# A change to a kernel

A Trainium2 kernel in raw Bass. Each change is traced through the code before it is run; then its result is given, and at the end why.

## The inputs

From the reference program:

~~~python
D_MODEL = 1024
BATCH = 1
SEQ = 512
DEPTH = 1
CHUNK = 64
POOL_GROUPS = 4
POOL_WINDOWS = (2, 4, 8, 16)
POOL_WIDTH = D_MODEL // 2
POOL_GROUP_DIM = POOL_WIDTH // POOL_GROUPS
SB_HEAD_DIM = 64
SB_HEADS = D_MODEL // 128
SB_WIDTH = SB_HEADS * SB_HEAD_DIM
SB_BLOCK = 128
MEM_LEN = 256
X_HEADS = 4
X_HEAD_DIM = D_MODEL // 16
X_WIDTH = X_HEADS * X_HEAD_DIM
N_BRANCHES = 3
D_FF = -(-8 * D_MODEL // (3 * 256)) * 256
RMS_EPS = 1e-6
IN_WIDTH = POOL_WIDTH + 3 * SB_WIDTH + X_WIDTH + N_BRANCHES * D_MODEL
DEPTH_2 = 2
N_MIXERS = 2
N_HGRN_LAYERS = (DEPTH_2 + 1) // 2
N_MLA_LAYERS = DEPTH_2 // 2
HGRN_EXPAND = 128
HGRN_HEADS = D_MODEL // HGRN_EXPAND
HGRN_VDIM = D_MODEL // HGRN_HEADS
HGRN_CHUNK = 64
MLA_HEADS = D_MODEL // 128
MLA_NOPE = 128
MLA_ROPE = 64
MLA_QK_HEAD = MLA_NOPE + MLA_ROPE
MLA_V_HEAD = 128
MLA_Q_LORA = D_MODEL // 4
MLA_KV_LORA = D_MODEL // 4
ROPE_THETA = 10000.0
Q_BLOCK = 128
D_FF_2 = 2816
FFN_CONV = 3
_drawn_inputs = setup_inputs
def setup_inputs(seed=0):
    out = dict(first_inputs(seed))
    for name, value in second_inputs(seed + 1).items():
        if name != "x":
            out[name + "_2"] = value
    return out
def setup_inputs(seed=0):
    import zlib
    import numpy as np
    out = dict(_drawn_inputs(seed))
    spreads = {}
    factors = {'pool_scale': 3.601,
     'norm_mem': 8.0,
     'norm_mix_post': 3.002,
     'norm_ffn_pre': 2.834,
     'norm_ffn_post': 4.221,
     'norm_mix_2': 5.392,
     'norm_ffn_2': 4.335,
     'hgrn_out_norm_2': 7.423,
     'mla_q_a_norm_2': 8.0,
     'mla_kv_a_norm_2': 8.0,
     'mla_q_norm_2': 8.0,
     'mla_k_norm_2': 8.0,
     'ffn_conv_b_2': 8.0}
    for name, (base, spread) in spreads.items():
        noise = np.random.default_rng([zlib.crc32(name.encode()), seed]).standard_normal(out[name].shape)
        drawn = base * np.exp(spread * noise) if base else spread * noise
        out[name] = __import__('jax').numpy.asarray(drawn.astype(out[name].dtype))
    for name, factor in factors.items():
        out[name] = (out[name] * factor).astype(out[name].dtype)
    return out
~~~

## The kernel

This version passes the check below. Parts that the changes do not touch are left out, as marked.

~~~python
from contextlib import ExitStack
import numpy as np
import concourse.bass as bass
from concourse import mybir
P = 128
S = 512
D = 1024
KD = D // P
M = 256
FF = 2816
NFF = FF // P
GROUPS = (12, NFF - 12)
# ... lines 13 to 52 left out
    def mark(self, *event):
        self.n += 1
        assert self.table.setdefault(event, self.n) == self.n, event
        return self.sem, 1
    def at(self, *event):
        return self.sem, self.table[event] if self.counted else 0
class NoInstruction:
    def then_inc(self, sem, by):
        return self
# ... lines 62 to 71 left out
    def wait_ge(self, sem, value):
        if self.real and self.met.get(id(sem), 0) < value:
            self.met[id(sem)] = value
            self.op.wait_ge(sem, value)
# ... lines 76 to 79 left out
class Memory:
    def __init__(self, nc, ctx):
# ... lines 82 to 87 left out
        self.nh = sb("normed_high", KD * TILE, F32R)
        self.nl = sb("normed_low", KD * TILE, F32R)
# ... lines 90 to 99 left out
        self.a_bank = ctx.enter_context(nc.psum_tensor("ps_attend", [P, 4 * 512], F32))
        self.T = Signal(sem("s_tensor_done"))
        self.A = Signal(sem("s_scalar_done"))
        self.V = Signal(sem("s_vector_done"))
# ... lines 104 to 106 left out
        self.s_lo = sem("s_weights_low")
# ... lines 108 to 120 left out
    def gb(self, b, w=512, off=0):
        return self.g_bank[:, b * 512 + off:b * 512 + off + w]
    def ab(self, b, w=512, off=0):
        return self.a_bank[:, b * 512 + off:b * 512 + off + w]
    def bank(self, b, w=512):
# ... lines 126 to 152 left out
def unit_of(m, *event):
    return m.U.table[event] - 1
def high_to(m, s, u):
    while s.unit <= min(u, m.n_units - 1):
        high(m, s)
# ... lines 158 to 170 left out
def pe_tile(m, t, event, out, xh, xl, quarters=range(4)):
    base = take_unit(m, t)
    w = TILE
    for q in quarters:
        pairs = [(kb, xh[:, kb * w:(kb + 1) * w], xl[:, kb * w:(kb + 1) * w]) for kb in (2 * q, 2 * q + 1)]
        ins = products(m, t, out, base, pairs, start=q == 0, stop=q == 3)
        if q == 3:
            ins.then_inc(*m.U.mark(*event))
            t.unit += 1
# ... lines 180 to 189 left out
def pe_wide(m, t, kb, events, xh, xl, bank=None, half=()):
    bank = bank or m.gb
# ... lines 192 to 235 left out
def residual_tile(m, j):
    sl = slice(j * TILE, (j + 1) * TILE)
    return m.h[:, sl], m.nh[:, sl], m.nl[:, sl]
def low_done(m, stage, j, half):
    return (m.G if stage == "hgrn" and j >= GPSIMD_LOWS else m.V).at(*piece_event(stage, "low", j, half))
def pe_norm_start(m, t, stage, events):
    if stage == "hgrn":
        t.wait_ge(*m.A.at("ffn0out", "rstd", 1))
    for kb, half in pieces(stage):
# ... lines 245 to 247 left out
        pe_wide(m, t, kb, events, m.nh, m.nl, half=half)
# ... lines 249 to 252 left out
    elif stage != "ffn0":
# ... lines 254 to 267 left out
def act_norm_start(m, s, stage, first):
    first = unit_of(m, *first)
# ... lines 270 to 276 left out
def dve_scaled(m, v, dst, ps, scale=1.0):
    if scale == 1.0:
        return v.op.tensor_tensor(dst, ps, m.rstd[:, 0:dst.shape[1]], ALU.mult)
    return v.op.scalar_tensor_tensor(out=dst, in0=ps, scalar=scale, in1=m.rstd[:, 0:dst.shape[1]], op0=ALU.mult,
                                     op1=ALU.mult)
def pe_keep_busy(m, t, bank, widths):
    for w in widths:
        t.op.matmul(bank[:, 0:w], m.col("ones", 0, P), m.col("levels", 0, w), start=True, stop=True)
# ... lines 285 to 425 left out
    bank = pool_bank(g)
# ... lines 427 to 433 left out
    s.op.activation(dst, m.gb(pool_bank(g)), ACT.Identity, scale=m.col("pool_scale", g))\
# ... lines 435 to 443 left out
def dve_pool(m, v, g, between):
# ... lines 445 to 449 left out
    elif g:
        v.wait_ge(*m.T.at("in", "total"))
    dve_scaled(m, v, p, m.gb(pool_bank(g))).then_inc(*m.V.mark("pool", "token", g))
# ... lines 453 to 470 left out
def pe_cross(m, t):
    keys, vals, xq, prob, pt = cross_tiles(m)
    def tile(tb, half):
        bank = pool_bank(tb + 1)
# ... lines 475 to 479 left out
        pe_tile(m, t, event, m.gb(bank), m.nh, m.nl, (2 * half, 2 * half + 1))
# ... lines 481 to 492 left out
    for tb in range(TB):
# ... lines 494 to 499 left out
        else:
            t.wait_ge(*m.A.at("pool", "scaled", 1))
            pe_tile(m, t, ("stick", "k", 0), m.gb(3), m.nh, m.nl, (0,))
# ... lines 503 to 507 left out
    pe_tile(m, t, ("stick", "k", 0), m.gb(3), m.nh, m.nl, (1,))
# ... lines 509 to 518 left out
    pe_tile(m, t, ("stick", "k", 0), m.gb(3), m.nh, m.nl, (2, 3))
    pe_pool(m, t, TB - 1)
    for u in range(2):
        base = take_unit(m, t)
        for k in range(4):
# ... lines 524 to 527 left out
            elif k > 1:
# ... lines 529 to 535 left out
def act_cross(m, s):
# ... lines 537 to 545 left out
    for tb in range(TB):
# ... lines 547 to 553 left out
        if tb:
            probs(tb - 1)
            high_to(m, s, unit_of(m, "pool", tb) + SLOTS)
            act_pool(m, s, tb - 1)
    probs(TB - 1)
    high_to(m, s, unit_of(m, "stick", "q", 0) + SLOTS)
# ... lines 560 to 564 left out
    for u in range(2):
        if u:
            high_to(m, s, unit_of(m, "stick", "k", 0) + SLOTS)
# ... lines 568 to 575 left out
def dve_cross(m, v):
# ... lines 577 to 580 left out
    for j in range(2):
        v.wait_ge(*m.U.at("cross", "q", j))
        dve_scaled(m, v, xq[:, j * TILE:(j + 1) * TILE], m.gb(j)).then_inc(*m.V.mark("cross", "q", j))
# ... lines 584 to 700 left out
def pe_stick_pooled(m, t, i):
    base = take_unit(m, t)
    for half in range(2):
# ... lines 704 to 706 left out
        elif i:
# ... lines 708 to 715 left out
def pe_stick(m, t, i):
    vt = stick_tiles(m)[2]
    for n, name in enumerate(("q", "k", "v")):
        if i:
            t.wait_ge(*(m.V.at("stick", "pooled", i - 1, 0) if n == 2 else m.V.at("stick", f"gate{2 * n}", i - 1, 1)))
        elif n == 2:
# ... lines 722 to 724 left out
        pe_tile(m, t, ("stick", name, i), stick_bank(m, n, i), m.nh, m.nl)
# ... lines 726 to 732 left out
    pe_tile(m, t, ("stick", "gate0", i, 0), m.gb(0), m.nh, m.nl)
    pe_tile(m, t, ("stick", "gate2", i, 0), m.gb(1), m.nh, m.nl)
    pe_stick_suffix(m, t, i, 0)
    t.wait_ge(*m.V.at("stick", "gate0", i, 0))
    pe_tile(m, t, ("stick", "gate0", i, 1), m.gb(0), m.nh, m.nl)
    pe_stick_scores(m, t, i, 1)
    t.wait_ge(*m.V.at("stick", "gate2", i, 0))
    pe_tile(m, t, ("stick", "gate2", i, 1), m.gb(1), m.nh, m.nl)
# ... lines 741 to 764 left out
def act_stick(m, s, i):
    vtok = stick_tiles(m)[3]
    keep = [m.rstd2, m.ss[:, :]]
    first = unit_of(m, "stick", "v", i) - 2
# ... lines 769 to 807 left out
def dve_stick(m, v, i):
# ... lines 809 to 819 left out
    def gate0(half):
        v.wait_ge(*m.U.at("stick", "gate0", i, half))
        dve_scaled(m, v, keep[half], m.gb(0)).then_inc(*m.V.mark("stick", "gate0", i, half))
    def gate2(half):
        v.wait_ge(*m.U.at("stick", "gate2", i, half))
        dve_scaled(m, v, m.sq_tile(half), m.gb(1)).then_inc(*m.V.mark("stick", "gate2", i, half))
        v.wait_ge(*m.A.at("stick", "gate2", i, half))
        v.wait_ge(*m.A.at("cross", "kept", 7))
        v.op.tensor_tensor(y(half), y(half), m.sq_tile(half), ALU.mult).then_inc(*m.V.mark("stick", "gated", i, half))
# ... lines 829 to 835 left out
    for n, (name, dst) in enumerate((("q", q), ("k", k), ("v", vt))):
# ... lines 837 to 840 left out
        dve_scaled(m, v, dst, stick_bank(m, n, i), 0.125 if n == 0 else 1.0).then_inc(*m.V.mark("stick", name, i))
# ... lines 842 to 856 left out
def pe_merge(m, t):
    for j in range(0, KD, 2):
        for n in range(2):
            t.wait_ge(*(m.V.at("merge", "gate", j - 2 + n) if j else m.V.at("stick", "gate0" if n == 0 else "gate2", 3, 1)))
            pe_tile(m, t, ("merge", "gate", j + n), m.gb(n), m.nh, m.nl)
# ... lines 862 to 865 left out
        for n in range(2):
            t.wait_ge(*(m.V.at("merge", "gated", j - 2 + n) if j else m.V.at("stick", "pooled", 3, n)))
# ... lines 868 to 884 left out
def dve_merge(m, v):
    for j in range(0, KD, 2):
        for n in range(2):
# ... lines 888 to 890 left out
            dve_scaled(m, v, m.sq_tile(n), m.gb(n)).then_inc(*m.V.mark("merge", "gate", j + n))
            if j == 0 and n == 0:
                dve_stick_low_out(m, v, 3)
        for n in range(2):
# ... lines 895 to 897 left out
            v.op.tensor_tensor(m.sq_tile(n), m.sq_tile(n), m.gb(2 + n), ALU.mult)\
                .then_inc(*m.V.mark("merge", "gated", j + n))
            v.wait_ge(*m.V.at("merge", "gated", j + n))
# ... lines 901 to 907 left out
def pe_project_mix(m, t):
# ... lines 909 to 912 left out
    for j in range(WIDE, KD - 1):
        t.wait_ge(*(m.V.at("merge", "gate", 2 + j) if 3 < j < 6 else m.V.at("merge", "gated", 7 if j == 3 else 6)))
        pe_tile(m, t, ("mixed", j), mixed_bank(m, j), hi, lo)
# ... lines 916 to 955 left out
def act_project_mix(m, s):
    first = unit_of(m, "mixed", 0)
# ... lines 958 to 978 left out
    return m.bank(j) if stage == "hgrn" and j >= WIDE else m.big_tile(j)
def act_post_norm(m, s, before, stage, gain):
    late = fourth_unit(m, stage)
    for n, (j, half) in enumerate(pieces(stage)):
# ... lines 983 to 993 left out
        elif half != (0,) and j < 3:
# ... lines 995 to 1048 left out
def fourth_unit(m, stage):
    return unit_of(m, *(("ffn0", "up", 0, 0, 0) if stage == "ffn0" else ("hgrn", "f", 0))) + WIDE
def units_by_vector(m):
    return (fourth_unit(m, "ffn0"), fourth_unit(m, "hgrn") - 1, unit_of(m, "mla", "values", 1, TB - 1),
            unit_of(m, "ffn2", "projected", 2))
# ... lines 1054 to 1070 left out
def pe_down_bank_free(m, t, n, g, b):
# ... lines 1072 to 1074 left out
    elif n:
        t.wait_ge(*m.V.at(stage, "low", g, count - 2 + (b - 4) // 2))
    elif g:
# ... lines 1078 to 1080 left out
def pe_ffn(m, t, n):
    stage = f"ffn{n}"
    pe_norm_start(m, t, stage, [(stage, "up", 0, k // 2, k % 2) for k in range(WIDE)])
    for g, count in enumerate(GROUPS):
        for idx in range(count):
            for half in range(2):
# ... lines 1087 to 1091 left out
                elif idx > 1:
                    t.wait_ge(*m.V.at(stage, "scaled", g, 0 if idx == 4 and n == 0 and g == 0 else idx - 2, half))
                elif g and n == 0:
                    t.wait_ge(*m.A.at(stage, "kept", 0, b))
                elif g:
                    t.wait_ge(*m.V.at(stage, "residual", 0, b))
                out = ffn_bank(m, n, g, idx, half)
                if n == 0 and g == 0 and (idx, half) == (2, 0):
                    pe_tile(m, t, (stage, "up", g, idx, half), out, m.nh, m.nl, (0, 1, 2))
                    pe_norm_total(m, t, stage)
                    pe_tile(m, t, (stage, "up", g, idx, half), out, m.nh, m.nl, (3,))
                else:
                    pe_tile(m, t, (stage, "up", g, idx, half), out, m.nh, m.nl)
# ... lines 1105 to 1139 left out
def act_ffn(m, s, n):
# ... lines 1141 to 1145 left out
    for g, count in enumerate(GROUPS):
        s.tables(SILU)
        for idx in range(count):
            for half in range(2):
                y, c = ffn_y(m, n, idx, half), 22 * half + tile0 + idx
                s.wait_ge(*m.V.at(stage, "scaled", g, idx, half))
                if n:
                    if idx > 1:
                        s.wait_ge(*(m.V.at(stage, "low", g, idx - 2) if half else m.A.at(stage, "silu", g, idx - 2)))
                    elif g:
# ... lines 1156 to 1158 left out
                high_to(m, s, unit_of(m, stage, "up", g, idx, half) + SLOTS)
# ... lines 1160 to 1169 left out
        last = unit_of(m, stage, "out", g, KD - 1)
        if n == 1 and g == 0:
            high_to(m, s, last - 3)
            act_rope(m, s)
        high_to(m, s, last + (SLOTS - 1 if n else SLOTS - 2))
        for j in range(KD):
# ... lines 1176 to 1178 left out
            elif n == 0 and j < KD - 1:
                s.wait_ge(*m.V.at(stage, "kept", g, j))
                act_square(m, s, stage + "out", j, branch_tile(m, "hgrn", j))
            elif n == 0:
# ... lines 1183 to 1187 left out
            elif n == 1 and g:
# ... lines 1189 to 1195 left out
def dve_ffn(m, v, n):
# ... lines 1197 to 1201 left out
    for g, count in enumerate(GROUPS):
        for idx in range(count):
# ... lines 1204 to 1206 left out
            for half in range(2):
                y, u, c = ffn_y(m, n, idx, half), m.sq_tile(half), 22 * half + tile0 + idx
                v.wait_ge(*m.U.at(stage, "up", g, idx, half))
                dve_scaled(m, v, u if n else y, ffn_bank(m, n, g, idx, half))\
# ... lines 1211 to 1227 left out
        for j in range(KD):
            f, (h, _, _) = m.big_tile(j), residual_tile(m, j)
            if n == 0 and g:
                out = branch_tile(m, "hgrn", j)
# ... lines 1232 to 1239 left out
            elif n == 1 and g:
                dve_residual(m, v, "mla", j, m.bank(j), ffn_out(m, stage, g, j), "g_mix2_1")
            elif n:
# ... lines 1243 to 1257 left out
def pe_post_ffn(m, t):
    t.wait_ge(*m.V.at("ffn0", "kept", 1, 1))
    pe_keep_busy(m, t, m.gb(1), (512, 256))
    pe_half_total(m, t, "ffn0out", 0)
    pe_keep_busy(m, t, m.gb(1), (128,))
    pe_half_total(m, t, "ffn0out", 1)
    pe_keep_busy(m, t, m.gb(1), (512, 512, 256))
# ... lines 1265 to 1272 left out
def pe_fourth_tile(m, t, stage, tile, quarters):
    begun = quarters[0] > 0
    base = take_unit(m, t, 0 if begun else WIDE)
    pairs = [(kb, m.high_tile(tile + kb), m.high_tile(tile + 8 + kb)) for q in quarters for kb in (2 * q, 2 * q + 1)]
# ... lines 1277 to 1280 left out
def pe_project_out(m, t, stage, rest):
    for j in range(WIDE + 1, KD):
        t.wait_ge(*m.V.at(stage, "residual", j - 4))
        pe_tile(m, t, (stage, "projected", j), m.gb(j % 4), *rest)
    for j in (4, 5, 6):
        t.wait_ge(*m.V.at(stage, "residual", j))
def act_project_out(m, s, stage, gain):
    first = unit_of(m, stage, "projected", 0)
# ... lines 1289 to 1297 left out
    raw = m.col("hgrn_lb", 0, 8)
    v.op.tensor_tensor(m.small[:, 24:32], raw, raw, ALU.subtract).then_inc(*m.V.mark("bounds", "raw"))
def dve_lower_bounds(m, v):
    lb, e, oml = m.small[:, 16:24], m.small[:, 24:32], m.small[:, 32:40]
    v.wait_ge(*m.A.at("bounds", "exp"))
    v.op.reciprocal(lb, e).then_inc(*m.V.mark("bounds", "part"))
    v.wait_ge(*m.V.at("bounds", "part"))
    v.op.tensor_tensor(e, e, lb, ALU.mult).then_inc(*m.V.mark("bounds", "share"))
    v.wait_ge(*m.V.at("bounds", "share"))
    v.op.tensor_tensor(lb, e, e, ALU.subtract).then_inc(*m.V.mark("bounds", "low"))
    v.wait_ge(*m.V.at("bounds", "low"))
    v.op.tensor_scalar(oml, lb, -1.0, 1.0, ALU.mult, ALU.add).then_inc(*m.V.mark("bounds"))
def act_lower_bounds(m, s):
    e = m.small[:, 24:32]
    s.wait_ge(*m.V.at("bounds", "raw"))
    s.op.activation(e, e, ACT.Exp).then_inc(*m.A.mark("bounds", "exp"))
class Head:
    def __init__(self, m, i=0):
        t, n = m.big_tile, i % 2
        self.key, self.qs, self.pair = t(2 * n), t(2 * n + 1), t(2 * n, 2)
        self.cum, self.next_cum = t(4 + n), t(5 - n)
        self.sg, self.vt, self.vtok, self.diag, self.eg, self.kb, self.tmp, self.o, self.qf = (t(k) for k in range(6, 15))
        self.cross = m.big[:, 15 * TILE:15 * TILE + 768]
        self.k0, self.q3 = (m.big[:, 16 * TILE + 256 + n * P:16 * TILE + 256 + (n + 1) * P] for n in range(2))
        places = [t(17), m.sq_tile(0), m.sq_tile(1), m.col("w_mix", 0, S)]
        self.xs = [places[(len(LEVELS) * i + n) % 4] for n in range(len(LEVELS))]
def level_before(i, n, back):
    k = len(LEVELS) * i + n - back
    return divmod(k, len(LEVELS)) if k >= 0 else None
def blocks(ap):
    return ap.rearrange("p (c t) -> p c t", c=TB)
def segments(ap, w):
    return ap.rearrange("p (n a w) -> p n a w", a=2, w=w)
def halves(ap, w):
    a = segments(ap, w)
    return a[:, :, 0, :], a[:, :, 1, :]
def left_and_right(pair, w):
    return bass.AP(pair.tensor, pair.offset, [list(pair.ap[0]), [2 * w, S // (2 * w)], [TILE + w, 2], [1, w]])
def level_bank(n):
    return 0 if n % 2 else 3
def out_bank(m, i):
# ... lines 1339 to 1344 stand in the diff
    bank = out_bank(m, i)
    if i < KD - 1:
        t.wait_ge(*m.V.at("hgrn", "q", i + 1))
    t.wait_ge(*m.A.at("hgrn", "vtok", i))
    t.wait_ge(*m.A.at("hgrn", "cross", i))
    t.wait_ge(*m.V.at("hgrn", "kept", i, LAST))
    for c in range(TB):
        t.op.matmul(bank[:, c * P:(c + 1) * P], x.vtok[:, c * P:(c + 1) * P], x.diag[:, c * P:(c + 1) * P], start=c == 0,
                    stop=False, skip_group_check=True)
    for c, a, b in ((0, 0, 384), (1, 384, 640), (2, 640, 768)):
        ins = t.op.matmul(bank[:, (c + 1) * P:(c + 1) * P + b - a], x.vtok[:, c * P:(c + 1) * P], x.cross[:, a:b], start=False,
                          stop=c == 2, skip_group_check=True)
    ins.then_inc(*m.T.mark("hgrn", "out", i))
def head_squares(m):
    return m.high_tile(16), m.high_tile(17), m.high_tile(18)[:, 0:P]
def pe_finish(m, t, i):
    hi, lo, ones = head_squares(m)
    if i:
        t.wait_ge(*m.A.at("hgrn", "cross", i))
    if i == KD - 1:
        t.wait_ge(*m.A.at("hgrn", "head_square", i))
        pe_sum_over_partitions(m, t, ("hgrn", "total", i), m.ab(1), m.ss[:, :])
    else:
        t.wait_ge(*m.A.at("hgrn", "ones"))
        t.wait_ge(*m.V.at("hgrn", "square_low", i))
        pe_split_sum(m, t, ("hgrn", "total", i), m.ab(1), ones, (hi, lo))
def pe_pairs(m, t, left, right, event, bank, w):
    n = max(w, 32)
    for c in range(0, S, P):
        for o in range(0, P, n if w < 32 else 2 * n):
            rows = slice(c + o, c + o + n)
            cols = rows if w < 32 else slice(c + o + n, c + o + 2 * n)
            ins = t.op.matmul(m.ab(bank)[o:o + n, cols], left[:, rows], right[:, cols], start=c == 0, stop=c == S - P,
                              skip_group_check=True)
    ins.then_inc(*m.T.mark(*event))
def pe_level(m, t, i, n):
    x = Head(m, i).xs[n]
    t.wait_ge(*m.V.at("hgrn", "factors", i, n))
    if n > 1:
        t.wait_ge(*m.V.at("hgrn", "kept", i, n - 2))
    elif n:
        t.wait_ge(*m.V.at("hgrn", "kept_own", i))
    elif not i:
        t.wait_ge(*m.A.at("hgrn", "rstd"))
    pe_pairs(m, t, x, x, ("hgrn", "pairs", i, n), level_bank(n), LEVELS[n])
def pe_across(m, t, i):
    x = Head(m, i)
    t.wait_ge(*m.V.at("hgrn", "across", i))
    if i == 0:
        t.wait_ge(*m.V.at("hgrn", "f", 1))
    else:
        t.wait_ge(*m.A.at("hgrn", "head_rstd", i - 1))
    kb, qf = x.kb, x.qf
    for kk, qq, out, first in ((kb[:, 0:P], qf[:, P:2 * P], 0, 1), (x.k0, qf[:, 2 * P:3 * P], 128, 0),
                               (x.k0, x.q3, 256, 0), (kb[:, P:2 * P], qf[:, 2 * P:3 * P], 384, 0),
                               (kb[:, P:2 * P], x.q3, 512, 1), (kb[:, 2 * P:3 * P], qf[:, 3 * P:4 * P], 640, 0)):
        ins = t.op.matmul(m.ab(1, P, out), kk, qq, start=bool(first), stop=False, skip_group_check=True)
    ins.then_inc(*m.T.mark("hgrn", "cross", i))
# ... lines 1403 to 1433 stand in the diff
        pe_level(m, t, i, 1)
        q_tile((0, 1))
        pe_level(m, t, i, 2)
        q_tile((2, 3))
        pe_across(m, t, i)
        v_tile((0,))
# ... lines 1440 to 1484 stand in the diff
    for i in range(KD):
        pe_head(m, t, i)
    pe_attend(m, t, KD - 1)
    pe_project_step(m, t, 5)
    pe_finish(m, t, KD - 1)
    pe_project_step(m, t, 6)
    t.wait_ge(*m.V.at("hgrn", "g", KD - 1))
    pe_fourth_tile(m, t, "ffn1", 0, (0, 1))
    pe_project_step(m, t, 7)
    pe_fourth_tile(m, t, "ffn1", 0, (2, 3))
    pe_project_out(m, t, "ffn1", (m.bigr[:, 0:8 * TILE], m.bigr[:, 8 * TILE:16 * TILE]))
def act_attend(m, s, i):
    x = Head(m, i)
    s.wait_ge(*m.T.at("hgrn", "out", i))
    if i:
        s.wait_ge(*m.T.at("hgrn", "total", i - 1))
        s.wait_ge(*m.V.at("hgrn", "low_out", i - 1))
    s.op.activation(m.ss[:, :], out_bank(m, i), ACT.Square).then_inc(*m.A.mark("hgrn", "head_square", i))
    s.op.activation(x.o, out_bank(m, i), ACT.Copy).then_inc(*m.A.mark("hgrn", "o", i))
    if i < KD - 1:
        s.wait_ge(*m.A.at("hgrn", "head_square", i))
        s.op.activation(head_squares(m)[0], m.ss[:, :], ACT.Copy).then_inc(*m.A.mark("hgrn", "square_high", i))
def act_head_rstd(m, s, i):
    s.tables(LOGEXP)
    s.wait_ge(*m.T.at("hgrn", "total", i))
    if i:
        s.wait_ge(*m.V.at("hgrn", "normed", i - 1))
    act_rstd(m, s, ("hgrn", "head_rstd", i), m.rstd2, m.ab(1), P)
def act_high_out(m, s, i):
    s.wait_ge(*m.V.at("hgrn", "gated", i))
    s.op.activation(m.high_tile(i), Head(m).o, ACT.Copy).then_inc(*m.A.mark("hgrn", "high_out", i))
def act_decays(m, s, i, n):
    x = Head(m, i).xs[n]
    s.wait_ge(*m.V.at("hgrn", "distances", i, n))
    s.op.activation(x, x, ACT.Exp).then_inc(*m.A.mark("hgrn", "decays", i, n))
def act_sigmoid(m, s, i):
    tmp = Head(m).tmp
    s.tables(LOGEXP)
    s.wait_ge(*m.V.at("hgrn", "f", i))
    s.op.activation(tmp, tmp, ACT.Exp, scale=-1.0).then_inc(*m.A.mark("hgrn", "f_exp", i))
    s.wait_ge(*m.A.at("hgrn", "f_exp", i))
    s.op.activation(tmp, tmp, ACT.Ln, bias=m.col("one")).then_inc(*m.A.mark("hgrn", "f_ln", i))
    s.wait_ge(*m.A.at("hgrn", "f_ln", i))
    s.op.activation(tmp, tmp, ACT.Exp, scale=-1.0).then_inc(*m.A.mark("hgrn", "f", i))
def act_log(m, s, i):
    tmp = Head(m).tmp
    s.tables(LOGEXP)
    s.wait_ge(*m.V.at("hgrn", "forget", i))
    s.op.activation(tmp, tmp, ACT.Ln).then_inc(*m.A.mark("hgrn", "log", i))
def act_silu(m, s, what, i, tile):
    s.tables(SILU)
    s.wait_ge(*m.V.at("hgrn", what, i))
    s.op.activation(tile, tile, ACT.Silu).then_inc(*m.A.mark("hgrn", what, i))
# ... lines 1538 to 1544 stand in the diff
        act_attend(m, s, i - 1)
        s.wait_ge(*m.T.at("hgrn", "cross", i - 1))
    s.tables(LOGEXP)
    s.wait_ge(*m.V.at("hgrn", "cum", i))
    s.op.activation(x.eg, x.cum, ACT.Exp).then_inc(*m.A.mark("hgrn", "eg", i))
    act_decays(m, s, i, 2)
    high_to(m, s, u + (2 if i else 3))
    for c in range(TB):
        sl = slice(c * P, (c + 1) * P)
        ins = s.op.activation(x.kb[:, sl], x.cum[:, sl], ACT.Exp, scale=-1.0, bias=x.cum[:, sl.stop - 1:sl.stop])
    ins.then_inc(*m.A.mark("hgrn", "to_end", i))
    act_decays(m, s, i, 3)
    s.wait_ge(*m.T.at("hgrn", "vtok", i))
# ... lines 1558 to 1570 stand in the diff
    s.tables(LOGEXP)
    act_decays(m, s, i, 5)
    if i:
        act_high_out(m, s, i - 1)
    act_decays(m, s, i, 6)
    s.wait_ge(*m.T.at("hgrn", "cross", i))
    s.op.activation(x.cross, m.ab(1, 768), ACT.Copy).then_inc(*m.A.mark("hgrn", "cross", i))
    if last:
# ... lines 1579 to 1585 stand in the diff
    act_norm_start(m, s, "hgrn", ("hgrn", "f", 0))
    s.op.activation(head_squares(m)[2], m.col("ones", 0, P), ACT.Copy).then_inc(*m.A.mark("hgrn", "ones"))
    act_sigmoid(m, s, 0)
    high_to(m, s, unit_of(m, "hgrn", "g", 0) + 3)
    act_log(m, s, 0)
    act_silu(m, s, "q", 0, x.qs)
    s.tables(LOGEXP)
    act_decays(m, s, 0, 0)
# ... lines 1594 to 1600 stand in the diff
    act_project_out(m, s, "ffn1", "g_ffn2_0")
def dve_distances(m, v, i, n):
    x, w = Head(m, i), LEVELS[n]
    (g0, g1), (x0, x1) = halves(x.cum, w), halves(x.xs[n], w)
    mid = g0[:, :, w - 1:w].broadcast_to([P, S // (2 * w), w])
    before = level_before(i, n, 4)
    if before:
        v.wait_ge(*m.T.at("hgrn", "pairs", *before))
    v.op.tensor_tensor(x0, mid, g0, ALU.subtract)
    v.op.tensor_tensor(x1, g1, mid, ALU.subtract).then_inc(*m.V.mark("hgrn", "distances", i, n))
def dve_factors(m, v, i, n):
    x, w = Head(m, i), LEVELS[n]
    v.wait_ge(*m.A.at("hgrn", "decays", i, n))
    if n == 0:
        v.wait_ge(*m.A.at("hgrn", "q", i))
    xs = segments(x.xs[n], w)
    v.op.tensor_tensor(xs, xs, left_and_right(x.pair, w), ALU.mult).then_inc(*m.V.mark("hgrn", "factors", i, n))
def dve_level_there(m, v, i, n):
    v.wait_ge(*m.T.at("hgrn", "pairs", i, n))
    v.wait_ge(*(m.V.at("hgrn", "kept", i, n - 1) if n else m.V.at("hgrn", "kept_own", i)))
def dve_keep_level(m, v, i, n):
    w, pairs = LEVELS[n], P // (2 * LEVELS[n])
    mask = halves(m.col("levels", n * P, P), w)[1].bitcast(U32)
    mask = mask.broadcast_to([P, TB, w]) if pairs == 1 else mask.unsqueeze(1).broadcast_to([P, TB, pairs, w])
    part = lambda ap: blocks(ap).rearrange("p c (n a w) -> p c n a w", a=2, w=w)[:, :, :, 1, :]
    v.op.copy_predicated(part(Head(m).diag), mask, part(m.ab(level_bank(n)))).then_inc(*m.V.mark("hgrn", "kept", i, n))
def dve_wait_only(m, v):
    v.op.tensor_copy(m.small[:, 48:49], m.small[:, 16:17])
def dve_forget(m, v, i):
    x = Head(m, i)
    v.wait_ge(*m.A.at("hgrn", "f", i))
    v.op.tensor_scalar(x.tmp, x.tmp, m.small[:, 32 + i:33 + i], m.small[:, 16 + i:17 + i], ALU.mult, ALU.add)\
        .then_inc(*m.V.mark("hgrn", "bounded", i))
    v.wait_ge(*m.V.at("hgrn", "bounded", i))
    if i > 1:
        v.wait_ge(*m.T.at("hgrn", "own", i - 2))
    v.op.tensor_scalar(x.key, x.tmp, -1.0, 1.0, ALU.mult, ALU.add).then_inc(*m.V.mark("hgrn", "key", i))
    v.op.tensor_scalar(x.tmp, x.tmp, 2.0 ** -63, None, ALU.max).then_inc(*m.V.mark("hgrn", "forget", i))
def dve_cum(m, v, i):
    x = Head(m, i)
    v.wait_ge(*m.A.at("hgrn", "log", i))
    if i > 1:
        v.wait_ge(*m.A.at("hgrn", "to_end", i - 2))
    v.op.tensor_tensor_scan(x.cum, m.col("scan_keep", 0, S), x.tmp, 0.0, ALU.mult, ALU.add)\
        .then_inc(*m.V.mark("hgrn", "cum", i))
    v.wait_ge(*m.V.at("hgrn", "cum", i))
def dve_f(m, v, i):
    v.wait_ge(*m.U.at("hgrn", "f", i))
    if i:
        v.wait_ge(*m.V.at("hgrn", "cum", i - 1))
    dve_scaled(m, v, Head(m).tmp, f_bank(m, i)).then_inc(*m.V.mark("hgrn", "f", i))
def dve_q(m, v, i):
    v.wait_ge(*m.U.at("hgrn", "q", i))
    if i > 1:
        v.wait_ge(*m.T.at("hgrn", "own", i - 2))
    dve_scaled(m, v, Head(m, i).qs, m.gb(1)).then_inc(*m.V.mark("hgrn", "q", i))
def dve_v(m, v, i):
    v.wait_ge(*m.U.at("hgrn", "v", i))
    if i:
        v.wait_ge(*m.T.at("hgrn", "vtok", i - 1))
# ... lines 1661 to 1669 stand in the diff
    v.op.scalar_tensor_tensor(out=x.o, in0=x.o, scalar=m.col("g_hgrn_out"), in1=m.rstd2, op0=ALU.mult, op1=ALU.mult)\
        .then_inc(*m.V.mark("hgrn", "normed", i))
def dve_gated(m, v, i):
# ... lines 1673 to 1679 stand in the diff
        .then_inc(*m.V.mark("hgrn", "low_out", i))
def dve_across(m, v, i):
    x = Head(m, i)
    v.wait_ge(*m.A.at("hgrn", "eg", i))
    v.op.tensor_tensor(x.qf, x.qs, x.eg, ALU.mult).then_inc(*m.V.mark("hgrn", "qf", i))
    v.wait_ge(*m.A.at("hgrn", "to_end", i))
    v.op.tensor_tensor(x.kb, x.kb, x.key, ALU.mult).then_inc(*m.V.mark("hgrn", "decayed", i))
    v.wait_ge(*m.V.at("hgrn", "decayed", i))
    v.op.tensor_scalar(x.k0, x.kb[:, 0:P], x.eg[:, 2 * P - 1:2 * P], None, ALU.mult)
    v.op.tensor_scalar(x.q3, x.qf[:, 3 * P:4 * P], x.eg[:, 3 * P - 1:3 * P], None, ALU.mult)\
        .then_inc(*m.V.mark("hgrn", "across", i))
def dve_head_square_low(m, v, i):
    hi, lo, _ = head_squares(m)
    v.wait_ge(*m.A.at("hgrn", "square_high", i))
    if i:
        v.wait_ge(*m.T.at("hgrn", "total", i - 1))
    v.op.tensor_tensor(lo, m.ss[:, :], hi.bitcast(F32), ALU.subtract).then_inc(*m.V.mark("hgrn", "square_low", i))
def dve_head(m, v, i):
    x = Head(m, i)
    last = i == KD - 1
    dve_factors(m, v, i, 0)
    if i:
        dve_v(m, v, i)
    dve_factors(m, v, i, 1)
    dve_distances(m, v, i, 2)
    v.wait_ge(*m.T.at("hgrn", "own", i))
    v.wait_ge(*(m.T.at("hgrn", "out", i - 1) if i else m.V.at("hgrn", "cleared")))
    dve_wait_only(m, v)
    mask = m.col("ident", 0, P).bitcast(U32).unsqueeze(1).broadcast_to([P, TB, P])
    v.op.copy_predicated(blocks(x.diag), mask, blocks(m.ab(0))).then_inc(*m.V.mark("hgrn", "kept_own", i))
    dve_level_there(m, v, i, 0)
    dve_distances(m, v, i, 3)
# ... lines 1712 to 1717 stand in the diff
    if not last:
        dve_f(m, v, i + 1)
    else:
        dve_wait_only(m, v)
    dve_keep_level(m, v, i, 1)
    if i == 0:
        dve_distances(m, v, i, 4)
        dve_factors(m, v, i, 3)
        dve_forget(m, v, i + 1)
        dve_level_there(m, v, i, 2)
        dve_q(m, v, i + 1)
        dve_keep_level(m, v, i, 2)
        dve_distances(m, v, i, 5)
        dve_factors(m, v, i, 4)
        dve_level_there(m, v, i, 3)
        dve_cum(m, v, i + 1)
        dve_keep_level(m, v, i, 3)
        dve_distances(m, v, i, 6)
        dve_level_there(m, v, i, 4)
        dve_factors(m, v, i, 5)
        dve_keep_level(m, v, i, 4)
        dve_factors(m, v, i, 6)
        dve_g(m, v, i)
        dve_level_there(m, v, i, 5)
        dve_distances(m, v, i + 1, 0)
        dve_keep_level(m, v, i, 5)
        dve_level_there(m, v, i, 6)
        dve_distances(m, v, i + 1, 1)
        dve_keep_level(m, v, i, 6)
        return
    dve_level_there(m, v, i, 2)
    dve_distances(m, v, i, 4)
    dve_keep_level(m, v, i, 2)
    dve_factors(m, v, i, 3)
    if not last:
        dve_forget(m, v, i + 1)
    dve_normed(m, v, i - 1)
    if not last:
        dve_q(m, v, i + 1)
    dve_distances(m, v, i, 5)
    dve_factors(m, v, i, 4)
    if not last:
        dve_cum(m, v, i + 1)
    dve_gated(m, v, i - 1)
    dve_distances(m, v, i, 6)
    dve_level_there(m, v, i, 3)
    dve_factors(m, v, i, 5)
    dve_keep_level(m, v, i, 3)
    dve_level_there(m, v, i, 4)
# ... lines 1767 to 1774 stand in the diff
    dve_keep_level(m, v, i, 5)
    dve_level_there(m, v, i, 6)
    if not last:
        dve_distances(m, v, i + 1, 1)
    else:
        dve_wait_only(m, v)
    dve_keep_level(m, v, i, 6)
def dve_recurrence(m, v):
    v.wait_ge(*m.A.at("hgrn", "rstd"))
    dve_f(m, v, 0)
    dve_q(m, v, 0)
    dve_v(m, v, 0)
    v.op.memset(Head(m).diag, 0.0).then_inc(*m.V.mark("hgrn", "cleared"))
    v.wait_ge(*m.V.at("bounds"))
    dve_forget(m, v, 0)
    dve_cum(m, v, 0)
    dve_distances(m, v, 0, 0)
    dve_distances(m, v, 0, 1)
    for i in range(KD):
        dve_head(m, v, i)
    dve_normed(m, v, KD - 1)
    dve_gated(m, v, KD - 1)
    dve_low_out(m, v, KD - 1)
    dve_project_out(m, v, "ffn1", "g_ffn2_0")
def act_rope(m, s):
    table, ang = m.big_tile(18), m.big_tile(16)
    s.tables(TRIG)
    s.wait_ge(*m.V.at("rope", "angle"))
    s.op.activation(table, ang, ACT.Sin, scale=m.col("rope_scale")).then_inc(*m.A.mark("rope", "sine"))
def dve_rope(m, v):
    table, ang, k = m.big_tile(18), m.big_tile(16), m.big_tile(17)
    cos = table[R64, :]
    two_pi = 2 * np.pi
    c1 = float(np.float32(6.28125))
    c2 = float(np.float32(np.round((two_pi - c1) * 2 ** 21) / 2 ** 21))
    c3 = float(np.float32(two_pi - c1 - c2))
    magic, lim = 12582912.0, 3.1415925
    v.wait_ge(m.s_pos, 16)
    v.op.tensor_copy(ang, table.bitcast(I32)).then_inc(*m.V.mark("rope", "position"))
    v.wait_ge(*m.V.at("rope", "position"))
    v.op.tensor_scalar(ang, ang, m.col("inv_freq"), None, ALU.mult).then_inc(*m.V.mark("rope", "turn"))
# ... lines 1816 to 1833 left out
class Latent:
    def __init__(self, m, h=0):
# ... lines 1836 to 1838 left out
        parts = lambda k: (m.nh[:, k * TILE:(k + 1) * TILE], m.nl[:, k * TILE:(k + 1) * TILE])
        self.q_parts, self.k_parts, self.kr_parts = parts(1 + h % 2), parts(5), parts(6)
        self.r_stack = m.nh[:, (3 + h % 2) * TILE:(4 + h % 2) * TILE]
# ... lines 1842 to 1851 left out
        self.ident, self.mask = m.nl[:, 0:P], m.nl[:, P:2 * P]
# ... lines 1853 to 1855 left out
def pe_latent(m, t):
# ... lines 1857 to 1861 left out
    pe_tile(m, t, ("mla", "in", 3), m.gb(3), m.nh, m.nl, (0, 1))
    total(1, 1, x.squares[0])
    pe_tile(m, t, ("mla", "in", 3), m.gb(3), m.nh, m.nl, (2, 3))
    pe_tile(m, t, ("mla", "in", 4), m.ab(0), m.nh, m.nl, (0, 1))
    total(3, 2, x.squares[2])
    pe_tile(m, t, ("mla", "in", 4), m.ab(0), m.nh, m.nl, (2, 3))
def act_latent_rstd(m, s, j, out, bank):
    s.wait_ge(*m.T.at("mla", "total_in", j))
    s.op.activation(out, m.ab(bank), ACT.Ln, bias=m.col("eps2"), scale=1.0 / 256).then_inc(*m.A.mark("mla", "ln_in", j))
    s.wait_ge(*m.A.at("mla", "ln_in", j))
    s.op.activation(out, out, ACT.Exp, scale=-0.5).then_inc(*m.A.mark("mla", "rstd_in", j))
def act_latent(m, s):
    x = Latent(m)
    first = unit_of(m, "mla", "in", 0)
# ... lines 1876 to 1902 left out
def dve_latent(m, v):
# ... lines 1904 to 1936 left out
    dve_scaled(m, v, x.kr, m.ab(0)).then_inc(*m.V.mark("mla", "kr"))
# ... lines 1938 to 1969 left out
def act_front(m, s, h):
    x = Latent(m, h)
    for name in front_order(h):
# ... lines 1973 to 1977 left out
        elif name == "q":
# ... lines 1979 to 2068 left out
def pe_values(m, t, half, blocks):
    x = Latent(m)
    base = take_unit(m, t)
    for tb in blocks:
        bank = m.ab(tb)
        if half:
            t.wait_ge(*m.A.at("mla", "values", half - 1, tb))
        elif tb == 0:
            t.wait_ge(*m.V.at("mla", "kr"))
        elif tb < 3:
# ... lines 2079 to 2192 left out
        products(m, t, m.gb(b), take_unit(m, t, b), [(0, m.high_tile(8), m.high_tile(16))], stop=False)
# ... lines 2194 to 2227 left out
def act_heads(m, s):
    act_front(m, s, 0)
    act_key_rope(m, s)
    high_to(m, s, unit_of(m, "mla", "values", 0, TB - 1) + 3)
# ... lines 2232 to 2236 left out
    high_to(m, s, unit_of(m, "mla", "values", 1, TB - 1))
    act_front(m, s, 1)
    high_to(m, s, unit_of(m, "mla", "values", 1, TB - 1) + 2)
# ... lines 2240 to 2243 left out
    projected = unit_of(m, "ffn2", "projected", 0)
    for h in range(KD):
        if h + 2 < KD:
            high_to(m, s, unit_of(m, "mla", "front", "r", h + 2))
# ... lines 2248 to 2267 left out
    high_to(m, s, unit_of(m, "ffn2", "projected", 2) + 3)
    act_project_out(m, s, "ffn2", "g_ffn2_1")
def dve_heads(m, v):
# ... lines 2271 to 2278 left out
    dve_unit_low(m, v, unit_of(m, "mla", "values", 1, TB - 1))
# ... lines 2280 to 2282 left out
    for h in range(KD):
# ... lines 2284 to 2286 left out
        if h == KD - 2:
            dve_unit_low(m, v, unit_of(m, "ffn2", "projected", 2))
# ... lines 2289 to 2376 left out
def sync_program(m, q):
    q.op.dma_start(m.par[:, 0:FIRST_COLS], m.dram_par[:, 0:FIRST_COLS]).then_inc(m.s_gains, 16)
    for u in range(m.n_units):
# ... lines 2380 to 2384 left out
        elif u == 2:
# ... lines 2386 to 2393 left out
                sl = slice(2 * k * TILE, 2 * (k + 1) * TILE)
                q.op.dma_start(m.h[:, sl], m.dram_x[:, sl]).then_inc(m.s_x[k], 16)
        if u == SLOTS + WIDE + 2:
            q.op.dma_start(m.par[:, FIRST_COLS:NCOL], m.dram_par[:, FIRST_COLS:NCOL]).then_inc(m.s_par, 16)
            q.op.dma_start(m.big_tile(18).bitcast(I32), m.dram_pos).then_inc(m.s_pos, 16)
    for j in range(KD):
        sl = slice(j * TILE, (j + 1) * TILE)
        q.wait_ge(*m.V.at("ffn2", "residual", 1, j))
        q.op.dma_start(m.dram_out[:, sl], m.h[:, sl]).then_inc(m.s_out, 16)
    q.wait_ge(m.s_out, 16 * KD)
def weight_units(w):
    full, short = [], []
    def tile(mat, c, width=P):
        x = mat[:, c:c + width].reshape(-1, P, width).transpose(1, 0, 2)
        return np.pad(x, ((0, 0), (0, 0), (0, P - width))) if width < P else x
    def ffn(w_in, w_down):
        t0 = 0
        for n in GROUPS:
            for j in range(t0, t0 + n):
                full.extend((tile(w_in, j * P), tile(w_in, FF + j * P)))
            for j in range(t0, t0 + n):
                full.append(w_down[j * P:(j + 1) * P].reshape(P, KD, P))
            t0 += n
    w_in, gates = w["w_in"][0], 2304
    full += [tile(w["w_mem_kv"][0], j * P) for j in range(4)]
    full += [tile(w_in, 2048 + j * P) for j in range(2)]
    full += [tile(w_in, j * P) for j in range(4)]
    qkv = [[tile(w_in, 512 * (n + 1) + i * P) for n in range(3)] for i in range(4)]
    full += qkv[0][:2]
    for u in range(2):
        full.append(np.concatenate([tile(w["w_x_o"][0], (4 * u + k) * P) for k in range(4)], axis=1))
    for i in range(4):
        full += qkv[i] if i else qkv[i][2:]
        for j in (2 * i, 2 * i + 1):
            full += [tile(w_in, gates + b * D + j * P) for b in (0, 2)]
        full.append(np.concatenate([tile(w["w_pool_o"][0], j * P) for j in (2 * i, 2 * i + 1)], axis=1))
    for j in range(0, KD, 2):
        full += [tile(w_in, gates + D + k * P) for k in (j, j + 1)]
        full.append(np.concatenate([tile(w["w_sb_o"][0], k * P) for k in (j, j + 1)], axis=1))
    full += [tile(w["w_out"][0], j * P) for j in range(KD)]
# ... lines 2434 to 2443 stand in the diff
    mla = w["mla_w_in_2"][0]
    full += [tile(mla, j * P) for j in range(4)] + [rope(mla, 4 * P)]
    before = len(full)
    q, kv = w["mla_w_q_up_2"][0], w["mla_w_kv_up_2"][0]
    for h in range(KD):
        units = {"q": tile(q, h * MLA_SIZE), "r": rope(q, h * MLA_SIZE + P), "k": tile(kv, h * 2 * P)}
        short += [units[name] for name in front_order(h)]
    values = kv.reshape(-1, KD, 2, P)[:, :, 1].reshape(-1, D)
    full += [tile(values, half * 4 * P, 4 * P) for half in range(2)]
    full += [tile(w["mla_w_out_2"][0], j * P) for j in range(KD)]
    ffn(w["ffn_w_up_2"][1], w["ffn_w_down_2"][1])
    return full, short, before
def packed(parts, width):
    out = np.empty((len(parts), P, width), np.float32)
    for n, x in enumerate(parts):
        out[n] = x.reshape(P, width)
    return out
def parameters(w):
    par = np.zeros((P, NCOL), np.float32)
    def vec(name, v):
        v = np.asarray(v).reshape(-1)
        n = -(-v.size // P)
        par[:, COL[name]:COL[name] + n] = np.pad(v, (0, n * P - v.size)).reshape(n, P).T
    for name, key in (("g_mix_pre", "norm_mix_pre"), ("g_mem", "norm_mem"), ("pool_scale", "pool_scale"),
                      ("g_mix_post", "norm_mix_post"), ("g_ffn_pre", "norm_ffn_pre"), ("g_ffn_post", "norm_ffn_post"),
                      ("hgrn_lb", "hgrn_lower_bounds_2"), ("g_hgrn_out", "hgrn_out_norm_2"),
                      ("g_qa", "mla_q_a_norm_2"), ("g_kva", "mla_kv_a_norm_2"), ("g_q", "mla_q_norm_2"),
                      ("g_k", "mla_k_norm_2")):
        vec(name, w[key])
    for n in range(2):
        vec(f"g_mix2_{n}", w["norm_mix_2"][n])
        vec(f"g_ffn2_{n}", w["norm_ffn_2"][n])
        vec(f"conv_w{n}", w["ffn_conv_w_2"][n])
        vec(f"conv_b{n}", w["ffn_conv_b_2"][n])
    def mat(name, x):
        par[:x.shape[0], COL[name]:COL[name] + x.shape[1]] = x
    mat("w_mix", w["w_pool_mix"][0].transpose(1, 0, 2).reshape(P, 4 * P))
    r, c = np.arange(P)[:, None], np.arange(P)[None, :]
    mat("ident", r == c)
    mat("ones", np.ones((P, P)))
# ... lines 2484 to 2499 left out
    mat("eps2", np.full((P, 1), EPS * EPS))
    mat("eps192", np.full((P, 1), MLA_SIZE * EPS))
    mat("eps", np.full((P, 1), EPS))
# ... lines 2503 to 2510 left out
        m.n_units, m.before = n_full + N_SHORT, before
# ... lines 2512 to 2539 left out
def kernel(**inputs):
# ... lines 2541 to 2543 left out
    full, short, before = weight_units(w)
    arrays = {
# ... lines 2546 to 2549 left out
        "weights_full": packed(full, UNIT),
# ... lines 2551 to 2553 left out
    build(nc, len(full), before)
# ... lines 2555 to 2557 left out
~~~

## The check

Each version is built for the chip and then run in the instruction-level simulator with its race detector on. The run must end, and the outputs must be finite and agree with the reference within bounds. A version can fail by a data race, a semaphore race, a deadlock, NaN or inf, wrong values, a read of memory that it has not written, or a refusal by the build. The simulator fills memory that was never written with NaN and refuses most reads of bytes that still belong to an earlier tile.

## Change 1, to the kernel above

~~~diff
--- before.py
+++ after.py
@@ -1339,6 +1339,10 @@
     return m.gb(1) if i < KD - 1 else m.ab(3)
 def f_bank(m, i):
     return m.ab(2) if i == 1 else m.gb(0)
+def gate_bank(m, i):
+    return m.gb(3) if i < KD - 1 else m.gb(0)
+def gate_tile(m, i):
+    return Head(m).sg if i < KD - 1 else Head(m).tmp
 LAST = len(LEVELS) - 1
 def pe_attend(m, t, i):
     x = Head(m, i)
@@ -1403,31 +1407,33 @@
 def pe_head(m, t, i):
     x = Head(m, i)
     last = i == KD - 1
-    def f_tile():
-        if i:
-            t.wait_ge(*m.V.at("hgrn", "f", i))
-        pe_tile(m, t, ("hgrn", "f", i + 1), f_bank(m, i + 1), m.nh, m.nl)
+    def f_tile(n, quarters):
+        if n > 1:
+            t.wait_ge(*m.V.at("hgrn", "f", n - 1 if n > 2 else 0))
+        pe_tile(m, t, ("hgrn", "f", n), f_bank(m, n), m.nh, m.nl, quarters)
     def q_tile(quarters):
         t.wait_ge(*(m.A.at("hgrn", "o", i - 1) if i else m.V.at("hgrn", "q", 0)))
         pe_tile(m, t, ("hgrn", "q", i + 1), m.gb(1), m.nh, m.nl, quarters)
-    def g_tile(quarters):
-        if i:
-            t.wait_ge(*m.V.at("hgrn", "g", i - 1))
-        pe_tile(m, t, ("hgrn", "g", i), m.gb(3), m.nh, m.nl, quarters)
+    def g_tile(n, quarters):
+        if n == KD - 1:
+            t.wait_ge(*m.V.at("hgrn", "f", n))
+        elif n:
+            t.wait_ge(*m.V.at("hgrn", "g", n - 1))
+        pe_tile(m, t, ("hgrn", "g", n), gate_bank(m, n), m.nh, m.nl, quarters)
     def v_tile(quarters):
         t.wait_ge(*m.A.at("hgrn", "vtok", i))
         pe_tile(m, t, ("hgrn", "v", i + 1), m.gb(2), m.nh, m.nl, quarters)
     if i:
         pe_attend(m, t, i - 1)
     else:
-        g_tile(range(4))
-        f_tile()
+        g_tile(0, range(4))
+        f_tile(1, range(4))
     t.wait_ge(*m.V.at("hgrn", "key", i))
     t.wait_ge(*m.A.at("hgrn", "q", i))
     pe_pairs(m, t, x.key, x.qs, ("hgrn", "own", i), 0, 0)
     pe_level(m, t, i, 0)
-    if i and not last:
-        f_tile()
+    if last:
+        g_tile(i, (2, 3))
     t.wait_ge(*m.V.at("hgrn", "v", i))
     pe_to_tokens(m, t, ("hgrn", "vtok", i), m.gb(2), x.vt, TB)
     if i == 0:
@@ -1440,45 +1446,52 @@
         pe_level(m, t, i, 3)
         v_tile((1,))
         pe_level(m, t, i, 4)
-        v_tile((2,))
-        pe_keep_busy(m, t, m.gb(0), (512, 512))
+        v_tile((2, 3))
+        f_tile(2, (0,))
         pe_level(m, t, i, 5)
-        v_tile((3,))
+        f_tile(2, (1,))
         pe_level(m, t, i, 6)
-        pe_keep_busy(m, t, m.gb(0), (512, 512, 512))
+        f_tile(2, (2, 3))
         return
     if last:
-        g_tile(range(4))
+        pe_project_step(m, t, 0)
+    else:
+        q_tile(range(4))
     pe_level(m, t, i, 1)
     pe_level(m, t, i, 2)
     pe_finish(m, t, i - 1)
     if last:
-        pe_project_step(m, t, 0)
         pe_project_step(m, t, 1)
     else:
-        q_tile(range(4))
+        g_tile(i, range(4))
     pe_across(m, t, i)
-    if not last:
-        g_tile((0, 1))
+    if last:
+        pe_project_step(m, t, 2)
+    else:
+        v_tile((0, 1))
     pe_level(m, t, i, 3)
     pe_level(m, t, i, 4)
     if last:
-        pe_project_step(m, t, 2)
         pe_project_step(m, t, 3)
+    elif i + 2 < KD:
+        v_tile((2, 3))
+        f_tile(i + 2, (0, 1))
     else:
-        g_tile((2, 3))
-        v_tile((0, 1))
+        v_tile((2, 3))
     pe_level(m, t, i, 5)
     pe_level(m, t, i, 6)
     if last:
         pe_project_step(m, t, 4)
+    elif i + 2 < KD:
+        f_tile(i + 2, (2, 3))
     else:
-        v_tile((2, 3))
+        g_tile(i + 1, (0, 1))
 def pe_project_step(m, t, kb):
     t.wait_ge(*m.V.at("hgrn", "low_out", kb))
     if kb == 0:
         t.wait_ge(*m.A.at("hgrn", "o", KD - 2))
         t.wait_ge(*m.A.at("hgrn", "vtok", KD - 1))
+        t.wait_ge(*m.V.at("hgrn", "g", KD - 1))
     pe_wide(m, t, kb, [("ffn1", "projected", j) for j in range(WIDE)], m.bigr[:, 0:8 * TILE], m.bigr[:, 8 * TILE:16 * TILE])
 def pe_recurrence(m, t):
     pe_norm_start(m, t, "hgrn", [("hgrn", "f", 0), ("hgrn", "q", 0), ("hgrn", "v", 0)])
@@ -1538,7 +1551,7 @@
 def act_head(m, s, i):
     x = Head(m, i)
     last = i == KD - 1
-    u = unit_of(m, "hgrn", "g", i) - (2 if 0 < i < KD - 1 else 0)
+    u = unit_of(m, "hgrn", *(("q", i + 1) if 0 < i < KD - 1 else ("g", i)))
     if last:
         high_to(m, s, u + WIDE)
     if i:
@@ -1558,13 +1571,13 @@
     s.op.activation(x.vtok, m.gb(2), ACT.Copy).then_inc(*m.A.mark("hgrn", "vtok", i))
     if not last:
         act_sigmoid(m, s, i + 1)
-    high_to(m, s, u + 3)
+    high_to(m, s, u + (3 if i else 4))
     act_decays(m, s, i, 4)
     if i:
         act_head_rstd(m, s, i - 1)
     if not last:
         act_log(m, s, i + 1)
-        high_to(m, s, u + 4)
+        high_to(m, s, u + (4 if i else 5))
         act_silu(m, s, "q", i + 1, Head(m, i + 1).qs)
     if i:
         act_silu(m, s, "g", i - 1, x.sg)
@@ -1579,7 +1592,7 @@
         high_to(m, s, u + WIDE + 1)
         return
     act_decays(m, s, i + 1, 0)
-    high_to(m, s, u + 5)
+    high_to(m, s, u + (5 if i else 6))
     act_decays(m, s, i + 1, 1)
 def act_recurrence(m, s):
     x = Head(m)
@@ -1594,7 +1607,7 @@
     act_decays(m, s, 0, 1)
     for i in range(KD):
         act_head(m, s, i)
-    act_silu(m, s, "g", KD - 1, x.sg)
+    act_silu(m, s, "g", KD - 1, gate_tile(m, KD - 1))
     act_attend(m, s, KD - 1)
     act_head_rstd(m, s, KD - 1)
     act_high_out(m, s, KD - 1)
@@ -1661,9 +1674,11 @@
     dve_scaled(m, v, Head(m).vt, m.gb(2)).then_inc(*m.V.mark("hgrn", "v", i))
 def dve_g(m, v, i):
     v.wait_ge(*m.U.at("hgrn", "g", i))
-    if i:
+    if i == KD - 1:
+        v.wait_ge(*m.V.at("hgrn", "cum", i))
+    elif i:
         v.wait_ge(*m.V.at("hgrn", "gated", i - 1))
-    dve_scaled(m, v, Head(m).sg, m.gb(3)).then_inc(*m.V.mark("hgrn", "g", i))
+    dve_scaled(m, v, gate_tile(m, i), gate_bank(m, i)).then_inc(*m.V.mark("hgrn", "g", i))
 def dve_normed(m, v, i):
     x = Head(m)
     v.wait_ge(*m.A.at("hgrn", "head_rstd", i))
@@ -1673,7 +1688,7 @@
     x = Head(m)
     v.wait_ge(*m.V.at("hgrn", "normed", i))
     v.wait_ge(*m.A.at("hgrn", "g", i))
-    v.op.tensor_tensor(x.o, x.o, x.sg, ALU.mult).then_inc(*m.V.mark("hgrn", "gated", i))
+    v.op.tensor_tensor(x.o, x.o, gate_tile(m, i), ALU.mult).then_inc(*m.V.mark("hgrn", "gated", i))
 def dve_low_out(m, v, i):
     v.wait_ge(*m.A.at("hgrn", "high_out", i))
     v.op.tensor_tensor(m.high_tile(i + 8), Head(m).o, m.high_tile(i).bitcast(F32), ALU.subtract)\
@@ -1712,6 +1727,8 @@
     dve_keep_level(m, v, i, 0)
     if i:
         dve_head_square_low(m, v, i - 1)
+    if last:
+        dve_g(m, v, i)
     dve_factors(m, v, i, 2)
     dve_across(m, v, i)
     dve_level_there(m, v, i, 1)
@@ -1767,8 +1784,8 @@
     dve_low_out(m, v, i - 1)
     dve_keep_level(m, v, i, 4)
     dve_factors(m, v, i, 6)
-    dve_g(m, v, i)
     if not last:
+        dve_g(m, v, i)
         dve_distances(m, v, i + 1, 0)
     dve_level_there(m, v, i, 5)
     dve_wait_only(m, v)
@@ -2434,10 +2451,9 @@
     ffn(w["w_ffn_in"][0], w["w_ffn_out"][0])
     hgrn = w["hgrn_w_in_2"][0]
     q, f, v, g = ([tile(hgrn, part * D + h * P) for h in range(KD)] for part in range(4))
-    full += [f[0], q[0], v[0], g[0], f[1], q[1], v[1]]
+    full += [f[0], q[0], v[0], g[0], f[1], q[1], v[1], f[2]]
     for h in range(1, KD - 1):
-        full += [f[h + 1], q[h + 1], g[h], v[h + 1]]
-    full.append(g[KD - 1])
+        full += [q[h + 1], g[h], v[h + 1], f[h + 2] if h + 2 < KD else g[KD - 1]]
     full += [tile(w["hgrn_w_out_2"][0], j * P) for j in range(KD)]
     ffn(w["ffn_w_up_2"][0], w["ffn_w_down_2"][0])
     rope = lambda mat, c: tile(np.concatenate([mat[:, c:c + 64], mat[:, c + 32:c + 64], mat[:, c:c + 32]], axis=1), 0)
~~~

### Trace

1. The hunks, in diff order.
- `gate_bank` and `gate_tile` are new: gates 0..6 use gb(3) and `sg`, gate 7 uses gb(0) and `tmp`.
- `pe_head`: `f_tile` and `g_tile` take the head number. f(i+2) is produced in head i, and gate 7 straddles heads 6 and 7. Filler matmuls on gb(0) go away, and q, g, v and the project steps move.
- `pe_project_step(0)` gains a wait on V `g` 7.
- `act_head`: new `u` and new high_to bounds.
- The last silu and `dve_gated` use `gate_tile`.
- `dve_g`: a different wait for i=7. `dve_head` calls it earlier when last.
- `weight_units`: the order of the hgrn tiles changes.

2. Weight order against PE order. Let b be the unit of f0. The list gives f0,q0,v0,g0,f1,q1,v1,f2 = b..b+7. Then h=1 gives q2,g1,v2,f3 = b+8..b+11, h=5 gives q6,g5,v6,f7, and h=6 gives q7,g6,v7,g7 = b+28..b+31. The total is 8+24 = 32, against 7+24+1 = 32 before.
- PE head 0 runs g0, f1, q1, v1, f2.
- PE head 1 runs q2, g1, v2, f3.
- PE head 6 has i+2 = 8, so it runs q7, g6, v7 and `g_tile(i + 1, (0, 1))`. Head 7 runs `g_tile(i, (2, 3))`.
- The orders match, and projected 0 is b+32 in both.

3. Does a split tile lose its unit or its accumulation? `pe_tile` advances `t.unit` only at q==3, and starts only at q==0. Between the halves of g7 come `pe_attend(6)` (gb(1)), the own pairs (ab(0)) and level 0 (ab(3)). None takes a unit or writes gb(0). For f2, the quarters (0,), (1,) and (2,3) are separated by levels 5 and 6, in ab(0) and ab(3). The first-matmul clear described on the Trainium skill's PSUM page reaches only its own bank, so gb(0) keeps its bits.

4. gb(0). f2 waits on V `f` 0 (`n - 1 if n > 2 else 0`). f1 is in ab(2), so f0 is the right previous reader. f3 waits on V `f` 2, and f7 on V `f` 6. g7 waits on V `f` 7, whose `dve_f` reads f7 from gb(0). The wide projection then overwrites gb(0), and the added `t.wait_ge(*m.V.at("hgrn", "g", KD - 1))` orders it behind the read of g7. The removed filler had no reader. ab(2) still carries f1, and `pe_across` at i==0 still waits on V `f` 1.

5. gb(1), with q moved before level 1. `q_tile` waits on A `o` i-1, the later of two ACT reads of the attend output. The previous q(i) was read before that, since `pe_attend(i-1)` waits on V `q` i. The in-order PE queue carries this forward. `dve_q(i+1)` still waits on U `q`, and `pe_attend(i)` still waits on V `q` i+1.

6. gb(2) and gb(3). `v_tile` keeps its wait on A `vtok` i, and `pe_to_tokens` keeps V `v` i. g(i) for 1..6 waits on V `g` i-1, issued in DVE head i-1 before level 5. The fourth projection tile in gb(3) follows a wait on V `g` 7, later than `g` 6, so the last reader of gb(3) is covered.

7. Does gate 7 destroy a live `tmp`? `tmp` is big tile 12. Its last forget use is `dve_cum(7)` in DVE head 6: sigmoid 7, bounded, forget and `act_log(7)` all precede that scan through semaphores. `dve_g(7)` waits on V `cum` 7. Head 7 skips f, forget and cum, and ACT skips sigmoid and log. Next comes `act_silu(m, s, "g", KD - 1, gate_tile(m, KD - 1))`, waiting on V `g` 7, then `dve_gated(7)`, waiting on A `g` 7.
`sg` meanwhile keeps gate 6. Its silu runs in ACT head 7 and `dve_gated(6)` uses `gate_tile(m, 6)` = `sg`. Nothing writes `sg` afterwards in the recurrence, so dropping the wait on `gated` 6 is justified. For i<7 the old wait remains.

8. Does early `dve_g(7)` close a cycle? DVE reaches it after own 7, level 0 and `dve_head_square_low(6)`. U `g` 7 needs PE to pass `pe_attend(6)`, V `key` 7, A `q` 7, own, level 0 and the last quarters. `pe_attend(6)` needs A `vtok` and `cross` of 6, both in ACT head 6, and V `kept` 6. Level 0 needs factors (7,0), the first DVE act of head 7. `square_high` 6 needs T `out` 6, T `total` 5 and V `low_out` 5. All of these lie earlier, so no cycle.

9. Does step 0, now before level 1, close a cycle? It waits on V `low_out` 0, A `o` 6, A `vtok` 7 and V `g` 7. ACT `vtok` 7 sits behind decays 2 and 3, and decays 3 waits on distances (7,3). DVE issues those after `dve_level_there(7,0)`, which needs pairs (7,0), issued by PE before step 0. T `vtok` 7 is also before step 0. V `g` 7 is step 8. None needs level 1. Steps 1, 2, 3 and 4 need `low_out` 1..4 from earlier heads.

10. ACT high units. For i in 1..6, u = b+4+4i is q(i+1). The bounds are u+2 = v(i+1) before to_end, u+3 = f(i+2) before decays 4, u+4 = q(i+2), and u+5 = g(i+1). For i=1 q2 = b+8 and g1 = b+9 must exist already: head 0 has u = b+3, u+5 = b+8 and u+6 = b+9. f2 = b+7 comes with u+4, before decays (0,4), and PE needs it after level 4. g7 = b+31 is u+3 in head 6, needed only after level 6.
In head 7, u = b+31 and the first high_to reaches b+34, before step 0 needs b+32..b+34, if `WIDE` is 3 as the f,q,v list indicates.

11. Can a high wait for a slot that PE has not freed? The value of `SLOTS` and the body of `high` are left out. `pe_fourth_tile` takes a unit beside three held ones, so at least four slots are implied. With four, unit n needs n-4 finished.
- v(i+1) needs v(i), finished in head i-1.
- f(i+2) needs f(i+1), also finished in head i-1 (f1 and f2 in head 0).
- q(i+2) needs q(i+1), which PE finishes before level 1 after A `o` i-1, early in ACT head i.
- g(i+1) needs g(i), requested before decays (i+1,1). PE runs g(i) before across, and ACT has waited for T `cross` i by then.
- Head 0: b+8 needs f1, b+9 needs q1, which precedes across 0.
- b+33 needs g6, b+34 needs v7, and b+35 needs g7.
More slots only loosen this.

12. Was step 11 complete for g(i) before across? `g_tile(i)` needs unit u+1, made in the previous head, and V `g` i-1, also from that head. `pe_finish(i-1)` before it keeps its waits on `ones`, `square_low` and `cross` i-1. Across still waits on `head_rstd` i-1. ACT reaches that after sigmoid(i+1), which needs V `f` i+1. DVE does that after level 1, with U `f` i+1 set in head i-1. Decays 4 needs distances (i,4), behind pairs 2, and PE issues level 2 before across. No cycle.

13. Weighing. Every moved tile has a matching unit, bank wait and producer. The riskiest new access is `dve_scaled` writing gate 7 into `tmp` from gb(0). V `cum` 7 closes the tile, V `f` 7 closes the bank before it, and V `g` 7 closes it after. The remaining doubt is in the unprinted slot handling, and no printed line supports a failure. The version is expected to pass.

Verdict before the run: it passes the check (chance of passing: 86 in 100).

### Result

The version passed the check. It also gave the right result on a Trainium2 chip.

## Why change 1 passed

A near version failed with a data race:

~~~text
PsumBankConflict: PSUM bank conflict (core 0): PE WRITE(ps_attend) and the earlier Activation READ(ps_attend) both use PSUM bank 6, partitions 0-31, and nothing orders them: the earlier instruction is Activation instruction #656 and engine PE is only synchronized with Activation instructions through #655.
Prior Instruction I-3165 : ACT Activation wait:S[s_tensor_done]>=158 out=[dt.float32@scratch_set+7680:[[10240, 128], [1, 768]]] in=[dt.float32@ps_attend_set+512:[[2048, 128], [1, 768]], 0, 1, 0] func=ActivationFunctionType.Copy  update:S[s_scalar_done]++1
[cut]
~~~

From that version to this one (the hunks that bear on the fault; 8 others are left out):

~~~diff
--- before.py
+++ after.py
@@ -1341,5 +1341,7 @@
     return m.ab(2) if i == 1 else m.gb(0)
 def gate_bank(m, i):
-    return m.gb(3) if i < KD - 1 else m.ab(2)
+    return m.gb(3) if i < KD - 1 else m.gb(0)
+def gate_tile(m, i):
+    return Head(m).sg if i < KD - 1 else Head(m).tmp
 LAST = len(LEVELS) - 1
 def pe_attend(m, t, i):
@@ -1415,5 +1417,5 @@
     def g_tile(n, quarters):
         if n == KD - 1:
-            t.wait_ge(*m.V.at("hgrn", "f", 1))
+            t.wait_ge(*m.V.at("hgrn", "f", n))
         elif n:
             t.wait_ge(*m.V.at("hgrn", "g", n - 1))
~~~

`m.ab(1, 768)` is wider than a bank. In every head the ACT copy into `x.cross` reads all of ab(1) and the first 256 columns of ab(2). The message shows this: its input has 768 elements from offset 512 of `ps_attend`, and its output is at scratch 7680 = 15 × 512, the place of `x.cross`.

The near version put gate 7 in `m.ab(2)`, bank 6 if `ps_attend` follows four `gb` banks. Its only bank wait was V `f` 1, met in head 0. The PE write is likely the first half, `g_tile(i + 1, (0, 1))` at the end of head 6. `pe_level(6)` brings PE as far as A `decays` 6 through V `factors`. The cross copy is the next ACT instruction, which fits #655 against #656.

Here `gate_bank` returns `m.gb(0)`, which that copy does not read. V `f` 7 orders the last read of gb(0) before gate 7, and the new wait on V `g` 7 orders gate 7's read before the projection. The deciding rule is in the message and on the Trainium skill's PSUM page: two engines must be ordered on one bank and quadrant. The early `dve_g` writes `tmp` behind V `cum` 7, so `sg` keeps gate 6.

The trace in hindsight. The forecast was right. Step 4 decided it: gb(0)'s readers are ordered on both sides by V `f` 7 and V `g` 7; step 7 did the same for `tmp`. The trace did not remark that the cross copy spills into ab(2), the near version's fault, but its closing of the bank used here is sound.

Step 12 is false at one head: `pe_finish(i-1)` "keeps its waits on `ones`, `square_low` and `cross` i-1". At i = 1 the argument is 0 and `if i:` skips the cross wait; `pe_attend(0)` supplies it.

Steps 10 and 11 rest on left-out `WIDE`, `SLOTS` and `high`, and step 6 on the fourth tile's unprinted bank. The pass settles those doubts for this build.

To carry over. When a matmul output moves to another PSUM bank, list every access that reaches the bank by width, such as a 768-column read starting one bank earlier, and check that the new wait covers the last such read in the head where the write is issued.
